# A change to a kernel

A Trainium2 kernel in Tile. Each change is traced through the code before it is run; then its result is given, and at the end why.

## The inputs

From the reference program:

~~~python
D_MODEL = 1024
BATCH = 1
SEQ = 256
DEPTH = 2
N_MIXERS = 2
A_CONFIGS = ((128, 1), (512, 4), (2048, 16))
A_GROUPS = len(A_CONFIGS)
A_HEADS = 16
A_HEAD_DIM = D_MODEL // A_HEADS
A_WIDTH = A_HEADS * A_HEAD_DIM
N_BUCKETS = 32
MAX_DISTANCE = 2048
B_HEADS = 4
B_DK = D_MODEL // 2 // B_HEADS
B_DV = D_MODEL // B_HEADS
B_QK = B_HEADS * B_DK
B_V = B_HEADS * B_DV
B_GATE_RANK = 16
B_TAU = 16.0
B_CHUNK = 64
B_IN = 2 * B_QK + B_V + B_GATE_RANK + B_V
D_FF = 2816
CONV_W = 3
EPS = 1e-6
NEG_INF = -1e30
N_A = (DEPTH + 1) // 2
N_B = DEPTH // 2
kernel_name = "hybrid_dilated_gla_convffn"
_drawn_inputs = setup_inputs
def setup_inputs(seed: int = 0) -> dict:
    key = jax.random.key(seed)
    ks = jax.random.split(key, 24)
    f32 = jnp.float32
    nrm = lambda k, shape, s: jax.random.normal(k, shape, f32) * s
    D = D_MODEL
    return {
        "x": nrm(ks[0], (BATCH, SEQ, D), 1.0),
        "c": nrm(ks[1], (BATCH, D), 1.0),
        "w_in_a": nrm(ks[2], (N_A, D, A_GROUPS * 3 * A_WIDTH), D ** -0.5),
        "w_out_a": nrm(ks[3], (N_A, A_WIDTH, D), A_WIDTH ** -0.5),
        "rel_bias": nrm(ks[4], (N_BUCKETS, A_GROUPS * A_HEADS), 0.5),
        "w_in_b": nrm(ks[5], (N_B, D, B_IN), D ** -0.5),
        "w_gate_b": nrm(ks[6], (N_B, B_GATE_RANK, B_QK), B_GATE_RANK ** -0.5),
        "b_gate_b": nrm(ks[7], (N_B, B_QK), 0.1),
        "gnorm_b": 1.0 + nrm(ks[8], (N_B, B_DV), 0.02),
        "w_out_b": nrm(ks[9], (N_B, B_V, D), B_V ** -0.5),
        "norm_mix": 1.0 + nrm(ks[10], (DEPTH, D), 0.02),
        "norm_ffn": 1.0 + nrm(ks[11], (DEPTH, D), 0.02),
        "w_ada": nrm(ks[12], (DEPTH, D, 6 * D), 0.5 * D ** -0.5),
        "b_ada": nrm(ks[13], (DEPTH, 6 * D), 0.02),
        "w_up": nrm(ks[14], (DEPTH, D, 2 * D_FF), D ** -0.5),
        "conv_w": nrm(ks[15], (DEPTH, CONV_W, 2 * D_FF), CONV_W ** -0.5),
        "conv_b": nrm(ks[16], (DEPTH, 2 * D_FF), 0.02),
        "w_down": nrm(ks[17], (DEPTH, D_FF, D), D_FF ** -0.5),
        "norm_final": 1.0 + nrm(ks[18], (D,), 0.02),
    }
def setup_inputs(seed=0):
    import zlib
    import numpy as np
    out = dict(_drawn_inputs(seed))
    spreads = {}
    factors = {'b_gate_b': 6.001,
     'gnorm_b': 8.0,
     'norm_mix': 6.756,
     'norm_ffn': 6.659,
     'conv_b': 6.834,
     'norm_final': 2.894}
    for name, (base, spread) in spreads.items():
        noise = np.random.default_rng([zlib.crc32(name.encode()), seed]).standard_normal(out[name].shape)
        drawn = base * np.exp(spread * noise) if base else spread * noise
        out[name] = __import__('jax').numpy.asarray(drawn.astype(out[name].dtype))
    for name, factor in factors.items():
        out[name] = (out[name] * factor).astype(out[name].dtype)
    return out
~~~

## The kernel

This version passes the check below.

~~~python
import math
from contextlib import ExitStack, contextmanager
import numpy as np
import concourse.bass as bass
import concourse.tile as tile
from concourse import mybir
from concourse.masks import make_identity
from concourse._compat import with_exitstack
F32 = mybir.dt.float32
EXP_LN = "natural_log_exp_and_others"
F32R = mybir.dt.float32r
U32 = mybir.dt.uint32
AF = mybir.ActivationFunctionType
ALU = mybir.AluOpType
P = 128
D = 1024
T = 256
KT = D // P
E = 64
NPAIR = 8
NG = 3
FF = 2816
NFF = FF // P
NH_B = 4
CH = 64
EPS = 1e-6
NEG = -1e30
CONFIGS = ((128, 1), (512, 4), (2048, 16))
N_BUCKETS = 32
MAX_DISTANCE = 2048
ROWS = ((0, 512), (2, 128), (1, 128))
NROW = 768
KEYS = T + 2 * CH
C_BADA = 0
C_NMIX = C_BADA + 96
C_NFFN = C_NMIX + 16
C_NFIN = C_NFFN + 16
C_BG = C_NFIN + 8
C_GN = C_BG + 4
C_CW = C_GN + 2
C_CB = C_CW + 2 * 3 * 44
C_END = C_CB + 2 * 44
ADA_ORDER = [x for kt in range(KT) for x in ((0, kt), (1, kt))]
ADA_ORDER += [(2, kt) for kt in range(KT)]
ADA_ORDER += [x for kt in range(KT) for x in ((3, kt), (4, kt))]
ADA_ORDER += [(5, kt) for kt in range(KT)]
@with_exitstack
def trunk(ctx: ExitStack, tc: tile.TileContext, I, out):
    nc = tc.nc
    PSUM = bass.MemoryType.PSUM
    const = ctx.enter_context(tc.tile_pool(name="const", bufs=1))
    state = ctx.enter_context(tc.tile_pool(name="state", bufs=1))
    wraw = ctx.enter_context(tc.tile_pool(name="wraw", bufs=4))
    wspl = ctx.enter_context(tc.tile_pool(name="wspl", bufs=3))
    tmp = ctx.enter_context(tc.tile_pool(name="tmp", bufs=3))
    psum = ctx.enter_context(tc.tile_pool(name="psum", bufs=2, space=PSUM))
    dram = ctx.enter_context(tc.tile_pool(name="dram", bufs=1, space=bass.MemoryType.DRAM))
    cycle = iter("pstpstst" * 1000)
    def bank(name="ps", tag=None):
        tag = tag or next(cycle)
        return psum.tile([P, 512], F32, tag=tag, name=name, bufs={"p": 2, "s": 3, "t": 3}[tag])
    mm = nc.tensor.matmul
    def exp_ln_after(last):
        with tc.issue_after(last.ins):
            nc.scalar.preload_act_table_set(EXP_LN)
    c_row = wspl.tile([P, 2048], F32, tag="whi", name="c_row")
    nc.sync.dma_start(c_row[:1, :D], I["c"])
    x_all = state.tile([P, KT, T], F32, name="x_all")
    x = [x_all[:, kt, :] for kt in range(KT)]
    for i in range(2):
        nc.sync.dma_start(x_all[:, 4 * i : 4 * i + 4, :], I["xT"][:, 4 * i : 4 * i + 4, :])
    small = const.tile([P, C_END], F32, name="small")
    nc.sync.dma_start(small[:, :C_CW], I["small"][:, :C_CW])
    def col(at):
        return small[:, at : at + 1]
    ones_d = const.tile([P, P], F32, name="ones_d")
    nc.vector.memset(ones_d, 1.0 / D)
    eps = const.tile([P, 1], F32, name="eps")
    nc.vector.memset(eps, EPS)
    ident = const.tile([P, P], F32, name="ident")
    make_identity(nc, ident)
    c_bc = const.tile([P, D], F32, name="c_bc")
    for n in range(2):
        ps = bank("cb", "t")
        mm(ps, ones_d[:1, :], c_row[:1, 512 * n : 512 * n + 512], start=True, stop=True)
        silu = nc.scalar.activation(c_bc[:, 512 * n : 512 * n + 512], ps, AF.Silu, scale=float(D))
    exp_ln_after(silu)
    mod = {}
    def ada_chunk(l, n, engines="vv"):
        raw = wraw.tile([P, 2048], F32, tag="raw", name="ada_raw")
        nc.sync.dma_start(raw, I["w_ada"][l, n])
        for s in range(2):
            piece, kt = ADA_ORDER[2 * n + s]
            dot = tmp.tile([P, 1], F32, tag="dot", name="dot", bufs=4)
            w = raw[:, D * s : D * s + D]
            if engines[s] == "v":
                nc.vector.tensor_tensor_reduce(
                    w, w, c_bc, op0=ALU.mult, op1=ALU.add, scale=1.0, scalar=0.0, accum_out=dot,
                )
            else:
                nc.gpsimd.tensor_tensor(w, w, c_bc, op=ALU.mult)
                nc.scalar.activation(w, w, AF.Identity, accum_out=dot)
            m = state.tile([P, 1], F32, tag=f"mod{l}{piece}{kt}", name="mod")
            b = col(C_BADA + 48 * l + 8 * piece + kt)
            if piece in (1, 4):
                g = col((C_NMIX if piece == 1 else C_NFFN) + 8 * l + kt)
                sc = tmp.tile([P, 1], F32, tag="sc", name="sc", bufs=4)
                nc.vector.tensor_scalar(sc, dot, b, 1.0, op0=ALU.add, op1=ALU.add)
                nc.vector.tensor_tensor(m, sc, g, op=ALU.mult)
            else:
                nc.vector.tensor_tensor(m, dot, b, op=ALU.add)
            mod[l, piece, kt] = m
    last_load = [None]
    def split(src, n, dmas=1):
        raw = wraw.tile([P, 2048], F32, tag="raw", name="raw")
        for i in range(dmas):
            c = slice(n * i // dmas, n * (i + 1) // dmas)
            last_load[0] = nc.sync.dma_start(raw[:, c], src[:, c])
        hi = wspl.tile([P, 2048], F32R, tag="whi", name="whi")
        lo = wspl.tile([P, 2048], F32R, tag="wlo", name="wlo")
        for i in range(0, n, n // 2):
            c = slice(i, i + n // 2)
            nc.scalar.copy(hi[:, c], raw[:, c])
        for i in range(0, n, n // 2):
            c = slice(i, i + n // 2)
            nc.vector.tensor_tensor(lo[:, c], raw[:, c], hi[:, c].bitcast(F32), op=ALU.subtract)
        return hi, lo
    def mm3(ps, a, b, start, stop):
        mm(ps, a[0], b[0], start=start, stop=False)
        mm(ps, a[0], b[1], start=False, stop=False)
        return mm(ps, a[1], b[0], start=False, stop=stop)
    def hpart(name, dt, n=KT):
        return [state.tile([P, T], dt, tag=f"{name}{k}", name=name) for k in range(n)]
    norm_ops = []
    def rstd_of(squares, n=D, tag=None):
        ps = bank("ms", tag)
        for i, sq in enumerate(squares):
            a = mm(ps[:, :T], ones_d, sq, start=(i == 0), stop=(i == len(squares) - 1))
        ln = tmp.tile([P, T], F32, tag="ln", name="ln", bufs=2)
        nc.scalar.activation(ln, ps[:, :T], AF.Ln, bias=eps[:, 0:1], scale=D / n)
        r = tmp.tile([P, T], F32, tag="rstd", name="rstd", bufs=2)
        norm_ops[:] = a, nc.scalar.activation(r, ln, AF.Exp, scale=-0.5)
        return r
    sums = {}
    def add_square(kt):
        sq = tmp.tile([P, T], F32, tag="sq", name="sq")
        i = nc.scalar.activation(sq, x[kt], AF.Square)
        part = 0 if kt < 3 else 1 if kt < 7 else 2
        if kt in (0, 3, 7):
            sums[part] = sq
        else:
            acc = tmp.tile([P, T], F32, tag="sqacc", name="sqacc")
            (nc.gpsimd if kt < 3 else nc.vector).tensor_tensor(acc, sums[part], sq, op=ALU.add)
            sums[part] = acc
        if kt < 6:
            squared[0] = i
    def shift(pool, columns):
        pad = pool.tile([P, columns], F32, tag=f"pad{len(pads)}", name="pad")
        pads.append(pad)
    pads = []
    shift(state, 16)
    h_hi, h_lo = hpart("hhi", F32R), hpart("hlo", F32R)
    shift(state, 16)
    def by_residue(ap):
        return ap.rearrange("p (i r) -> p r i", r=4)
    def in_order(ap):
        return ap.rearrange("p (r i) -> p i r", r=4)
    def grouped(ap):
        return ap.rearrange("p (r i) -> p r i", r=4)
    def as_tokens(ap):
        return ap.rearrange("p (i r) -> p i r", r=4)
    chain = {}
    squared = [None, None]
    @contextmanager
    def behind(*those):
        with ExitStack() as st:
            for i in those:
                st.enter_context(tc.issue_after(i.ins))
            yield
    def normed(l, sub, r, kt):
        xr = tmp.tile([P, T], F32, tag="xr", name="xr")
        a, sh = mod[l, 3 * sub + 1, kt], mod[l, 3 * sub, kt]
        nc.vector.scalar_tensor_tensor(xr, x[kt], a[:, 0:1], r, op0=ALU.mult, op1=ALU.mult)
        src, hi, lo = xr[:, :], h_hi[kt][:, :], h_lo[kt][:, :]
        if (l, sub) == (0, 0):
            src, hi, lo = by_residue(src), grouped(hi), grouped(lo)
        i = nc.scalar.activation(hi, src, AF.Identity, bias=sh[:, 0:1])
        j = nc.vector.scalar_tensor_tensor(
            lo, src, sh[:, 0:1], hi.bitcast(F32), op0=ALU.add, op1=ALU.subtract
        )
        chain[kt] = chain[7] = i, j
        return h_hi[kt], h_lo[kt]
    def keep_warm(n):
        ps = bank("warm")
        for i in range(n):
            mm(ps[:, :P], ones_d, ones_d, start=True, stop=True)
    def all_normed(l, sub):
        r = rstd_of([sums[0], sums[1], sums[2]])
        with behind(norm_ops[0]):
            keep_warm(6)
        return [normed(l, sub, r, kt) for kt in range(KT)]
    def residual(l, sub, kt, ps):
        g = mod[l, 3 * sub + 2, kt]
        i = nc.vector.scalar_tensor_tensor(x[kt], ps, g[:, 0:1], x[kt], op0=ALU.mult, op1=ALU.add)
        if kt < 6:
            squared[1] = i
    def parts(w, at, n=P):
        return w[0][:, at : at + n], w[1][:, at : at + n]
    tab = const.tile([33, 48], F32, name="tab")
    nc.sync.dma_start(tab[:32, :], I["rel_bias"])
    nc.vector.memset(tab[32:33, :], 1.0)
    oh = wspl.tile([P, 2048], F32, tag="whi", name="oh")
    nc.sync.dma_start(oh[:33, :NROW], I["onehot"])
    rows_d = dram.tile([16, NROW], F32, name="rows_d")
    at_pool = tc.tile_pool(name="att", bufs=2)
    att = at_pool.__enter__()
    rows = att.tile([16, NROW], F32, tag="pt", name="rows")
    def load_bias(u):
        b = att.tile([P, KEYS + 3], F32, tag="bias", name="bias")
        r = rows_d[:, :]
        for hh in range(2):
            own, at = slice(CH * hh, CH * hh + CH), r.offset + (2 * u + hh) * NROW
            nc.sync.dma_start(b[own, 2 * CH :], bass.AP(r.tensor, at, [[4, CH], [1, T + 3]]))
            nc.sync.dma_start(b[own, 0 : 2 * CH].rearrange("p (g x) -> p g x", g=2),
                              bass.AP(r.tensor, at + 512, [[1, CH], [P, 2], [1, CH]]))
        return b[:, :]
    sq = wspl.tile([P, 2048], F32, tag="wlo", name="sq").rearrange("p (k t) -> p k t", k=KT)
    nc.vector.tensor_tensor(sq[:, 0:4, :], x_all[:, 0:4, :], x_all[:, 0:4, :], op=ALU.mult)
    nc.scalar.activation(sq[:, 4:8, :], x_all[:, 4:8, :], AF.Square)
    for n in (4, 2, 1):
        nc.vector.tensor_tensor(sq[:, 0:n, :], sq[:, 0:n, :], sq[:, n : 2 * n, :], op=ALU.add)
    r = rstd_of([sq[:, 0, :]])
    w0, h = [], []
    for kt in range(KT):
        ada_chunk(0, kt)
        h.append(normed(0, 0, r, kt))
        w0.append(split(I["w0"][kt], 15 * P, dmas=1 if kt else 2))
    with behind(*norm_ops):
        at = 0
        for g, n in ROWS:
            ps = bank("rows", "s")
            c = slice(at, at + n)
            mm(ps[:16, :n], tab[:, 16 * g : 16 * g + 16], oh[:33, c], start=True, stop=True)
            nc.scalar.copy(rows[:, c], ps[:16, :n])
            at += n
    with tc.issue_after(last_load[0].ins):
        nc.sync.dma_start(rows_d, rows)
        nc.sync.dma_start(small[:, C_CW:], I["small"][:, C_CW:])
    o_hi, o_lo = [], []
    rest = [(0, n) for n in range(8, 24)] + [(1, n) for n in range(24)]
    def next_ada():
        if rest:
            ada_chunk(*rest.pop(0))
    def attend(u, q, k, v, bias):
        m = tmp.tile([P, 16], F32, tag="m", name="m")
        prob = [att.tile([P, KEYS + 3], F32, tag="prob", name="prob", bufs=6) for _ in range(4)]
        pt = att.tile([P, 4, KEYS], F32, tag="pt", name="pt")
        heads = [slice(E * hh, E * hh + E) for hh in range(2)]
        def shared(s, r):
            n = T + r + r % 2
            for i, (a, b) in enumerate(((0, 0), (1, 0), (0, 1))):
                mm(s[:, 0:n], q[0][a][:, r].rearrange("p a b -> p (a b)"), k[0][b][:, 0:n], start=(i == 0), stop=(i == 2))
        def dilated(s, r):
            own = slice(CH * r, CH * r + CH)
            for g in (1, 2):
                at = T + r + CH * (g - 1)
                for e in heads:
                    mm(s[e, at : at + CH], q[g][e, own], k[g][e, own], start=True, stop=True)
        for h in range(2):
            s = [bank("s", "s") for _ in range(2)]
            shared(s[0], 2 * h)
            dilated(s[0], 2 * h)
            shared(s[1], 2 * h + 1)
            dilated(s[1], 2 * h + 1)
            for i in range(2):
                r = 2 * h + i
                back = bass.AP(bias.tensor, bias.offset + KEYS - 1 + r, [bias.ap[0], [-1, KEYS + r]])
                nc.vector.tensor_tensor_reduce(
                    prob[r][:, 0 : KEYS + r], s[i][:, 0 : KEYS + r], back,
                    op0=ALU.add, op1=ALU.max, scale=1.0, scalar=-3e38, accum_out=m[:, r : r + 1],
                )
        for h in range(2):
            rs = slice(2 * h, 2 * h + 2)
            nc.vector.tensor_scalar(m[:, 4:8][:, rs], m[:, 0:4][:, rs], -1.0, None, op0=ALU.mult)
            for r in (2 * h, 2 * h + 1):
                c = prob[r][:, 0 : KEYS + r]
                nc.scalar.activation(c, c, AF.Exp, bias=m[:, 4 + r : 5 + r], accum_out=m[:, 8 + r : 9 + r])
            nc.vector.reciprocal(m[:, 12:16][:, rs], m[:, 8:12][:, rs])
            for r in (2 * h, 2 * h + 1):
                f = m[:, 12 + r : 13 + r]
                pn = att.tile([P, KEYS], F32, tag="pn", name="pn", bufs=3)
                nc.vector.tensor_scalar(grouped(pn[:, 0:T]), by_residue(prob[r][:, 0:T]), f, None, op0=ALU.mult)
                nc.vector.tensor_scalar(pn[:, T:KEYS], prob[r][:, T + r : KEYS + r], f, None, op0=ALU.mult)
                t = bank("t", "t")
                for j in range(3):
                    c = slice(P * j, P * j + P)
                    nc.tensor.transpose(t[:, c], pn[:, c], ident)
                (nc.vector.tensor_copy if r % 2 else nc.scalar.copy)(pt[:, r, :], t[:, 0:KEYS])
        po = bank("po", "t")
        for n in range(2):
            for hh, e in enumerate(heads):
                mm(grouped(po[e, :T]), v[n][:, e], pt[:, :, P * n + E * hh : P * n + E * hh + E], start=(n == 0), stop=False)
        for r in range(4):
            for hh, e in enumerate(heads):
                at = P * (r % 2) + P + E * hh
                mm(po[e, CH * r : CH * r + CH], v[r // 2][:, at : at + E],
                   pt[:, r, T + E * hh : T + E * hh + E], start=False, stop=(r == 3))
        hi = att.tile([P, T], F32R, tag=f"ohi{u}", name="ohi", bufs=1)
        lo = att.tile([P, T], F32R, tag=f"olo{u}", name="olo", bufs=1)
        src, hv, lv = in_order(po[:, :T]), as_tokens(hi), as_tokens(lo)
        nc.scalar.copy(hv, src)
        nc.vector.tensor_tensor(lv, src, hv.bitcast(F32), op=ALU.subtract)
        o_hi.append(hi)
        o_lo.append(lo)
    def evacuate(q, k, g, pq, pk):
        if g:
            nc.scalar.mul(q[g], pq, 0.125)
            return nc.vector.tensor_copy(k[g], pk)
        qh, ql = q[0]
        for hh in range(2):
            own = slice(E * hh, E * hh + E)
            nc.scalar.mul(qh[own, :, hh, :], grouped(pq[own]), 0.125)
            nc.vector.scalar_tensor_tensor(ql[own, :, hh, :], grouped(pq[own]), 0.125, qh[own, :, hh, :].bitcast(F32),
                                           op0=ALU.mult, op1=ALU.subtract)
        pk = in_order(pk)
        kh, kl = (as_tokens(z[:, 0:T]) for z in k[0])
        nc.scalar.copy(kh, pk)
        return nc.vector.tensor_tensor(kl, pk, kh.bitcast(F32), op=ALU.subtract)
    def by_group(v, pv, n):
        copy = (nc.scalar.copy, nc.vector.tensor_copy)[n]
        top, low = slice(0, CH), slice(CH, P)
        copy(v[top, 0 : 2 * P], pv[top, 0 : 2 * P])
        copy(v[low, :].rearrange("p (g x) -> p g x", g=3)[:, ::2, :], pv[low, 0 : 3 * P].rearrange("p (g x) -> p g x", g=3)[:, ::2, :])
        nc.scalar.copy(v[low, P : 2 * P], pv[top, 2 * P : 3 * P])
        nc.scalar.copy(v[top, 2 * P : 3 * P], pv[low, P : 2 * P])
    q_pair = [[att.tile([P, 4, 2, CH], F32R, tag=f"q0{i}{j}", name="q", bufs=1) for j in range(2)] for i in range(2)]
    for z in q_pair[0] + q_pair[1]:
        nc.gpsimd.memset(z.bitcast(F32), 0.0)
    for u in range(NPAIR):
        with tc.issue_after(last_load[0].ins):
            bias = load_bias(u)
        q = [q_pair[u % 2]]
        k = [[att.tile([P, T + 4], F32R, tag=f"k0{i}", name="k") for i in range(2)]]
        for z in k[0]:
            nc.gpsimd.memset(z[:, T:].bitcast(F32), 0.0)
        for g in (1, 2):
            q.append(att.tile([P, T], F32, tag=f"q{g}", name="q"))
            k.append(att.tile([P, T], F32, tag=f"k{g}", name="k"))
        v = [att.tile([P, NG * P], F32, tag=f"v{t}", name="v") for t in range(2)]
        if u == 0:
            b0 = [bank("pqk", tg) for tg in "ssspp"]
            pqk = [b[:, T * i : T * i + T] for b in b0[:3] for i in range(2)]
            pv = b0[3:]
            b1 = [bank("pqk", "t") for _ in range(3)]
            pqk1 = [b[:, T * i : T * i + T] for b in b1 for i in range(2)]
            for kt in range(KT):
                s, e = kt == 0, kt == KT - 1
                for i in range(2 * NG):
                    mm3(pqk[i][:, :T], parts(w0[kt], P * i), h[kt], s and i % 2 == 0, e and i % 2 == 1)
                wv = parts(w0[kt], 6 * P, NG * P)
                for t in range(2):
                    ht = [y[:, P * t : P * t + P] for y in h[kt]]
                    mm3(pv[t][:, : NG * P], ht, wv, s, e)
                for i in range(2 * NG):
                    mm3(pqk1[i], parts(w0[kt], 9 * P + P * i), h[kt], s and i % 2 == 0, e and i % 2 == 1)
        if u < 2:
            for g in range(NG):
                evacuate(q, k, g, (pqk, pqk1)[u][2 * g], (pqk, pqk1)[u][2 * g + 1])
        else:
            for g in range(NG):
                w = split(I["wqk"][u - 2, g], 2048)
                pqk = bank("pqk", "p")
                pq, pk = pqk[:, :T], pqk[:, T:]
                for kt in range(KT):
                    s, e = kt == 0, kt == KT - 1
                    mm3(pq[:, :T], parts(w, 2 * P * kt), h[kt], s, False)
                    mm3(pk[:, :T], parts(w, 2 * P * kt + P), h[kt], False, e)
                with behind(evacuate(q, k, g, pq, pk)):
                    next_ada()
        if u > 0:
            pv = [bank("pv", "p") for _ in range(2)]
            for half in range(2):
                with behind(*chain[7]):
                    w = split(I["wv"][u - 1, half], 1536)
                for k4 in range(4):
                    kt = 4 * half + k4
                    wv = parts(w, 384 * k4, 384)
                    for t in range(2):
                        ht = [y[:, P * t : P * t + P] for y in h[kt]]
                        mm3(pv[t][:, :384], ht, wv, kt == 0, kt == KT - 1)
        for n in range(2):
            by_group(v[n], pv[n], n)
        attend(u, q, k, v, bias)
        if u == 1:
            for n in range(2):
                next_ada()
    o = list(zip(o_hi, o_lo))
    def project(src, o, l, sub):
        ends = []
        for n in range(4):
            w = split(src[n], 2048)
            ps = [bank("py", "ppst"[n])] * 2
            if n == 3:
                ps[1] = bank("py", "s")
            order = [(kt, i) for kt in range(KT) for i in range(2)]
            if n == 3:
                order.sort(key=lambda x: x[1])
            for kt, i in order:
                with behind(*(ends[n - 2 :][:1] if (n, kt) == (2, 2) else ())):
                    e = mm3(ps[i][:, T * i : T * i + T], parts(w, 2 * P * kt + P * i), o[kt],
                            kt == 0 and (n == 3 or i == 0), kt == KT - 1 and (n == 3 or i == 1))
            ends.append(e)
            for i in range(2):
                residual(l, sub, 2 * n + i, ps[i][:, T * i : T * i + T])
                add_square(2 * n + i)
    project(I["w_out_a"], o, 0, 0)
    at_pool.__exit__(None, None, None)
    def ffn(l):
        h = all_normed(l, 1)
        with tc.tile_pool(name=f"ffn{l}", bufs=2) as pool:
            g_hi = [pool.tile([P, T], F32R, tag=f"ghi{i}", name="ghi", bufs=1) for i in range(NFF)]
            g_lo = [pool.tile([P, T], F32R, tag=f"glo{i}", name="glo", bufs=1) for i in range(NFF)]
            for i in range(NFF):
                with behind(*(squared[:1], chain[3], chain[7])[min(i, 2)]):
                    w = split(I["w_up"][l, i], 2048)
                pab = bank("pab")
                pu = [pab[:, :T], pab[:, T:]]
                for kt in range(KT):
                    for s in range(2):
                        mm3(pu[s][:, :T], parts(w, 2 * P * kt + P * s), h[kt], kt == 0 and s == 0, kt == KT - 1 and s == 1)
                ab = []
                for s in range(2):
                    f = i + NFF * s
                    cw = [col(C_CW + 132 * l + 44 * j + f) for j in range(3)]
                    r = pool.tile([P, T], F32, tag=f"r{s}", name="r")
                    u = pu[s]
                    nc.scalar.activation(r, u[:, :T], AF.Identity, scale=cw[2], bias=col(C_CB + 44 * l + f))
                    nc.vector.scalar_tensor_tensor(r[:, 1:T], u[:, 0 : T - 1], cw[1], r[:, 1:T],
                                                   op0=ALU.mult, op1=ALU.add)
                    nc.vector.scalar_tensor_tensor(r[:, 2:T], u[:, 0 : T - 2], cw[0], r[:, 2:T],
                                                   op0=ALU.mult, op1=ALU.add)
                    ab.append(r)
                sa = pool.tile([P, T], F32, tag="sa", name="sa")
                silu = nc.scalar.activation(sa, ab[0], AF.Silu)
                g32 = pool.tile([P, T], F32, tag="g32", name="g32")
                nc.vector.tensor_tensor(g32, sa, ab[1], op=ALU.mult)
                nc.scalar.copy(g_hi[i], g32)
                nc.vector.tensor_tensor(g_lo[i], g32, g_hi[i].bitcast(F32), op=ALU.subtract)
                if i % (3, 5)[l] == 2 and i < 20:
                    with behind(*chain[7]):
                        next_ada()
            exp_ln_after(silu)
            for f2 in range(0, KT, 2):
                pd = [bank("pd") for _ in range(2)]
                for half, f in ((0, 0), (0, 1), (1, 0), (1, 1)):
                    w = split(I["w_down"][l, f2 + f, half], 11 * P)
                    for j in range(11):
                        i = 11 * half + j
                        mm3(pd[f][:, :T], parts(w, P * j), (g_hi[i], g_lo[i]), i == 0, i == NFF - 1)
                for f in range(2):
                    residual(l, 1, f2 + f, pd[f][:, :T])
                    add_square(f2 + f)
                    if l == 1 and f2 + f < KT - 1:
                        nc.scalar.mul(x[f2 + f], x[f2 + f], col(C_NFIN + f2 + f))
                    if l == 0 and f2 < 6:
                        next_ada()
    ffn(0)
    gl_pool = tc.tile_pool(name="gla", bufs=1)
    gla = gl_pool.__enter__()
    def gt(shape, name, dt=F32, bufs=1, tag=None):
        return gla.tile(shape, dt, tag=tag or name, name=name, bufs=bufs)
    nbg = gt([P, NH_B], "nbg")
    nc.vector.tensor_scalar(nbg, small[:, C_BG : C_BG + 4], -1.0, None, op0=ALU.mult)
    keep = gt([P, NH_B * T], "keep", tag="D")
    nc.gpsimd.memset(keep, 1.0)
    nc.gpsimd.memset(keep.rearrange("p (n c) -> p n c", c=CH)[:, :, 0:1], 0.0)
    h = all_normed(1, 0)
    causal = gt([P, 2, P], "causal")
    nc.sync.dma_start(causal, I["causal"])
    w_g = gt([16, 512], "w_g")
    nc.sync.dma_start(w_g, I["w_gate"])
    glr_copy = []
    def log_gates():
        with behind(*chain[5]):
            w_gl = split(I["w_glr"], 7 * 16 + P)
        ps = bank("glr", "t")
        for kt in range(KT):
            mm3(ps[:, :T], parts(w_gl, 16 * kt), h[kt], kt == 0, kt == KT - 1)
        glr = gt([16, T], "glr")
        glr_copy.append(nc.vector.tensor_copy(glr, ps[:16, :T]))
        nz = gt([P, NH_B * T], "nz", tag="A")
        for hd in range(NH_B):
            ps = bank("z", "sttt"[hd])
            mm(ps[:, :T], w_g[:, P * hd : P * hd + P], glr, start=True, stop=True)
            nc.scalar.activation(nz[:, T * hd : T * hd + T], ps[:, :T], AF.Identity,
                                 scale=-1.0, bias=nbg[:, hd : hd + 1])
        ea = gt([P, NH_B * T], "ea", tag="B")
        nc.scalar.activation(ea, nz, AF.Abs)
        nc.scalar.activation(ea, ea, AF.Exp, scale=-1.0)
        nc.scalar.activation(ea, ea, AF.Ln, bias=1.0)
        sp = gt([P, NH_B * T], "sp", tag="C")
        nc.vector.scalar_tensor_tensor(sp, nz, 0.0, ea, op0=ALU.max, op1=ALU.add)
        cs = gt([P, NH_B * T], "cs")
        nc.vector.tensor_tensor_scan(cs, keep, sp, 0.0, op0=ALU.mult, op1=ALU.add)
        cs3 = cs.rearrange("p (n c) -> p n c", c=CH)
        last = cs3[:, :, CH - 1 : CH]
        e_q, e_k, e_d = (gt([P, NH_B * T], n, tag=t) for n, t in (("e_q", "A"), ("e_k", "B"), ("e_d", "D")))
        nc.scalar.activation(e_q, cs, AF.Exp, scale=-1.0 / 16)
        nc.scalar.activation(e_k, cs, AF.Exp, scale=1.0 / 16)
        dl = gt([P, NH_B * T], "dl", tag="C")
        nc.vector.tensor_tensor(dl.rearrange("p (n c) -> p n c", c=CH), cs3,
                                last.to_broadcast([P, NH_B * 4, CH]), op=ALU.subtract)
        nc.scalar.activation(e_d, dl, AF.Exp, scale=1.0 / 16)
        dec = gt([P, NH_B * 4], "dec")
        nc.scalar.activation(dec, last.rearrange("p n c -> p (n c)"), AF.Exp, scale=-1.0 / 16)
        return e_q, e_k, e_d, dec
    pv = [[bank("pv", tg) for _ in range(2)] for tg in "ps"]
    for n in range(4):
        with behind(*(squared, chain[5], chain[7], glr_copy)[n]):
            w = split(I["w_v_b"][n], 2048)
            if n > 1:
                next_ada()
        for i in range(2):
            kt = 2 * n + i
            for t in range(2):
                ht = [y[:, P * t : P * t + P] for y in h[kt]]
                for s in range(2):
                    mm3(pv[t][s], ht, parts(w, D * i + 512 * s, 512), kt == 0, kt == KT - 1)
        if n == 1:
            e_q, e_k, e_d, dec = log_gates()
    v = [gt([P, D], f"v{t}") for t in range(2)]
    for t in range(2):
        nc.scalar.copy(v[t][:, 0:512], pv[t][0])
        nc.vector.tensor_copy(v[t][:, 512:D], pv[t][1])
    shift(gla, 8)
    o_n = []
    def states(hd):
        w = split(I["w_qk_b"][hd], 2048)
        pqk = bank("pqk", "p")
        pq, pk = pqk[:, :T], pqk[:, T:]
        for kt in range(KT):
            mm3(pq, parts(w, 2 * P * kt), h[kt], kt == 0, False)
            mm3(pk, parts(w, 2 * P * kt + P), h[kt], False, kt == KT - 1)
        c = slice(T * hd, T * hd + T)
        q_t, k_t, k_d = (gt([P, T], nm, bufs=2) for nm in ("q_t", "k_t", "k_d"))
        nc.vector.tensor_tensor(k_d, pk, e_d[:, c], op=ALU.mult)
        nc.vector.scalar_tensor_tensor(q_t, pq, P ** -0.5, e_q[:, c], op0=ALU.mult, op1=ALU.mult)
        nc.vector.tensor_tensor(k_t, pk, e_k[:, c], op=ALU.mult)
        ps = bank("kdt", "t")
        kd = gt([P, T], "kdT", bufs=2)
        for t in range(2):
            c = slice(P * t, P * t + P)
            nc.tensor.transpose(ps[:, c], k_d[:, c], ident)
        nc.scalar.copy(kd, ps[:, :T])
        pa = bank("a", "s")
        for t in range(2):
            c = slice(P * t, P * t + P)
            mm(pa[:, c], k_t[:, c], q_t[:, c], start=True, stop=True)
        a_t = gt([P, 2, P], "a_t", bufs=2)
        nc.gpsimd.memset(a_t, 0.0)
        nc.vector.copy_predicated(a_t, causal.bitcast(U32), pa[:, :T].rearrange("p (a b) -> p a b", a=2))
        vh = slice(T * hd, T * hd + T)
        st = []
        kv = bank("kv", "t")
        for n in range(3):
            t, r = n // 2, slice(CH * (n % 2), CH * (n % 2) + CH)
            d = (kv[:, :T], ps[:, T:], kv[:, T:])[n]
            mm(d, kd[r, P * t : P * t + P], v[t][r, vh], start=True, stop=True)
        for n in range(3):
            d = (kv[:, :T], ps[:, T:], kv[:, T:])[n]
            s = gt([P, T], f"st{n}", bufs=2)
            if n == 0:
                nc.scalar.copy(s, d)
            else:
                nc.vector.scalar_tensor_tensor(s, st[-1], dec[:, 4 * hd + n : 4 * hd + n + 1], d,
                                               op0=ALU.mult, op1=ALU.add)
            st.append(s)
        return q_t, a_t, st
    def output(hd, q_t, a_t, st):
        po = bank("o", "s")
        for et in range(2):
            ev = slice(T * hd + P * et, T * hd + P * et + P)
            for t in range(2):
                d = po[:, T * et + P * t : T * et + P * t + P]
                mm(d, v[t][:, ev], a_t[:, t, :], start=True, stop=False)
                for n in range(2 * t, 2 * t + 2):
                    if n:
                        mm(po[:, T * et + CH * n : T * et + CH * n + CH],
                           st[n - 1][:, P * et : P * et + P], q_t[:, CH * n : CH * n + CH],
                           start=False, stop=(n % 2 == 1))
        sq = gt([P, 2 * T], "osq", bufs=1)
        nc.scalar.activation(sq, po, AF.Square)
        acc = gt([P, T], "oacc", bufs=1)
        nc.vector.tensor_tensor(acc, sq[:, 0:T], sq[:, T : 2 * T], op=ALU.add)
        rr = rstd_of([acc], 256, "s")
        on = gt([P, 2, T], f"on{hd}")
        for et in range(2):
            nc.vector.scalar_tensor_tensor(on[:, et, :], po[:, T * et : T * et + T], col(C_GN + et), rr,
                                           op0=ALU.mult, op1=ALU.mult)
        o_n.append(on)
    r_g = []
    def gate(n):
        w = split(I["w_r_b"][n], 2048)
        pr = bank("pr", "p")
        for kt in range(KT):
            for s in range(2):
                mm3(pr[:, T * s : T * s + T], parts(w, 2 * P * kt + P * s), h[kt],
                    kt == 0 and s == 0, kt == KT - 1 and s == 1)
        if n % 2 == 0:
            r_g.append(gt([P, 4, T], "r4", tag=("C", "cs")[n // 2]))
        nc.scalar.copy(r_g[-1][:, 2 * (n % 2) : 2 * (n % 2) + 2, :], pr.rearrange("p (a b) -> p a b", a=2))
    s0 = states(0)
    s1 = states(1)
    output(0, *s0)
    s2 = states(2)
    output(1, *s1)
    s3 = states(3)
    output(2, *s2)
    gate(0)
    next_ada()
    output(3, *s3)
    for n in range(1, 4):
        gate(n)
        if n < 2:
            next_ada()
    o = []
    for n in range(4):
        r = r_g[n // 2][:, 2 * (n % 2) : 2 * (n % 2) + 2, :]
        with behind(*norm_ops):
            silu = nc.scalar.activation(r, r, AF.Silu)
        for et in range(2):
            i = 2 * n + et
            on = o_n[n][:, et, :]
            nc.vector.tensor_tensor(on, on, r[:, et, :], op=ALU.mult)
            hi, lo = gt([P, T], f"ohi{i}", F32R), gt([P, T], f"olo{i}", F32R)
            last_hi = nc.scalar.copy(hi, on)
            nc.vector.tensor_tensor(lo, on, hi.bitcast(F32), op=ALU.subtract)
            o.append((hi, lo))
    exp_ln_after(last_hi)
    project(I["w_out_b"], o, 1, 0)
    gl_pool.__exit__(None, None, None)
    ffn(1)
    r = rstd_of([sums[0], sums[1], sums[2]])
    for kt in range(2):
        nc.gpsimd.tensor_tensor(x[kt], x[kt], r, op=ALU.mult)
    for kt in range(2, KT - 1):
        nc.vector.tensor_tensor(x[kt], x[kt], r, op=ALU.mult)
    nc.vector.scalar_tensor_tensor(x[7], x[7], col(C_NFIN + 7), r, op0=ALU.mult, op1=ALU.mult)
    for eng, a, b in ((nc.sync, 2, 4), (nc.scalar, 0, 2), (nc.sync, 4, 6), (nc.sync, 6, 8)):
        eng.dma_start(out[a:b].rearrange("k p t -> p k t"), x_all[:, a:b, :])
def _bias_onehot():
    oh = np.zeros((33, NROW), np.float32)
    exact = N_BUCKETS // 2
    at = 0
    for g, size in ROWS:
        window, dilation = CONFIGS[g]
        dist = np.arange(512) - 255 if g == 0 else 4 * (np.arange(P) - 63)
        n = np.maximum(dist, exact).astype(np.float32)
        large = exact + (
            np.log(n / np.float32(exact)) / np.float32(math.log(MAX_DISTANCE / exact)) * np.float32(N_BUCKETS - exact)
        ).astype(np.int32)
        bucket = np.where(dist < exact, dist, np.minimum(large, N_BUCKETS - 1))
        ok = (dist >= 0) & (dist <= window) & (dist % dilation == 0) & (dist < T)
        for j in range(size):
            oh[bucket[j] if ok[j] else 32, at + j] = 1.0 if ok[j] else NEG
        at += size
    return oh
def _laid_out(a):
    A = {}
    def vec(v):
        return v.reshape(-1, P).T
    A["c"] = a["c"]
    A["small"] = np.concatenate(
        [vec(a[n]) for n in ("b_ada", "norm_mix", "norm_ffn", "norm_final", "b_gate_b", "gnorm_b", "conv_w", "conv_b")],
        axis=1,
    )
    A["xT"] = a["x"][0].T.reshape(KT, P, T).transpose(1, 0, 2)
    wa = a["w_ada"].reshape(2, D, 6, KT, P)
    wa = np.stack([wa[:, :, p, k, :] for p, k in ADA_ORDER], axis=1)
    A["w_ada"] = wa.reshape(2, 24, 2, D, P).transpose(0, 1, 4, 2, 3).reshape(2, 24, P, 2 * D)
    A["rel_bias"] = a["rel_bias"]
    A["onehot"] = _bias_onehot()
    w = a["w_in_a"][0].reshape(KT, P, NG, 3, NPAIR, P)
    qk = w[:, :, :, 0:2]
    A["w0"] = np.concatenate(
        [
            qk[:, :, :, :, 0].reshape(KT, P, 6 * P),
            w[:, :, :, 2, 0].reshape(KT, P, 3 * P),
            qk[:, :, :, :, 1].reshape(KT, P, 6 * P),
        ],
        axis=2,
    )
    A["wqk"] = qk[:, :, :, :, 2:].transpose(4, 2, 1, 0, 3, 5).reshape(6, NG, P, 2048)
    A["wv"] = w[:, :, :, 2, 1:].reshape(2, 4, P, NG, 7, P).transpose(4, 0, 2, 1, 3, 5).reshape(7, 2, P, 1536)
    def pairs(w):
        n = w.shape[1] // 256
        return w.reshape(KT, P, n, 256).transpose(2, 1, 0, 3).reshape(n, P, 2048)
    A["w_out_a"] = pairs(a["w_out_a"][0])
    A["w_out_b"] = pairs(a["w_out_b"][0])
    wu = a["w_up"].reshape(2, KT, P, 2, NFF, P)
    A["w_up"] = wu.transpose(0, 4, 2, 1, 3, 5).reshape(2, NFF, P, 2048)
    wd = a["w_down"].reshape(2, 2, 11, P, KT, P)
    A["w_down"] = wd.transpose(0, 4, 1, 3, 2, 5).reshape(2, KT, 2, P, 11 * P)
    wb = a["w_in_b"][0]
    A["w_qk_b"] = wb[:, 0:1024].reshape(KT, P, 2, NH_B, P).transpose(3, 1, 0, 2, 4).reshape(NH_B, P, 2048)
    A["w_v_b"] = wb[:, 1024:2048].reshape(4, 2, P, D).transpose(0, 2, 1, 3).reshape(4, P, 2 * D)
    A["w_glr"] = wb[:, 2048:2064].reshape(KT, P, 16).transpose(1, 0, 2).reshape(P, KT * 16)
    A["w_glr"] = np.pad(A["w_glr"], ((0, 0), (0, P - 16)))
    A["w_r_b"] = pairs(wb[:, 2064:])
    A["w_gate"] = a["w_gate_b"][0]
    s, t = np.arange(P)[:, None], np.arange(P)[None, :]
    A["causal"] = np.stack([(s // CH == t // CH) & (s <= t)] * 2, axis=1).astype(np.float32)
    return {k: np.ascontiguousarray(v) for k, v in A.items()}
def build(arrays):
    import concourse.bacc as bacc
    nc = bacc.Bacc("TRN2", target_bir_lowering=False, num_devices=1)
    I = {
        k: nc.dram_tensor(f"in_{k}", v.shape, mybir.dt.from_np(v.dtype), kind="ExternalInput").ap()
        for k, v in arrays.items()
    }
    out = nc.dram_tensor("out_y", (KT, P, T), F32, kind="ExternalOutput").ap()
    with tile.TileContext(nc, schedule_with_timeline_sim=True) as tc:
        trunk(tc, I, out)
    return nc
def kernel(**inputs):
    from concourse.bass_utils import run_bass_kernel_spmd
    arrays = _laid_out({k: np.asarray(v) for k, v in inputs.items()})
    nc = build(arrays)
    r = run_bass_kernel_spmd(nc, [{f"in_{k}": v for k, v in arrays.items()}], core_ids=[0])
    y = r.results[0]["out_y"]
    return np.ascontiguousarray(y.reshape(D, T).T.reshape(1, T, D))
~~~

## The check

Each version is built for the chip and then run in the instruction-level simulator with its race detector on. The run must end, and the outputs must be finite and agree with the reference within bounds. A version can fail by a data race, a semaphore race, a deadlock, NaN or inf, wrong values, a read of memory that it has not written, or a refusal by the build. The simulator fills memory that was never written with NaN and refuses most reads of bytes that still belong to an earlier tile. Tile gives a tile its slot at its first write; tiles of one tag take their slots in the order in which the code first writes them, while other ready work may be reordered; a deadlock over slots is found when the kernel is built.

## Change 1, to the kernel above

~~~diff
--- before.py
+++ after.py
@@ -130,7 +130,7 @@
         mm(ps, a[0], b[1], start=False, stop=False)
         return mm(ps, a[1], b[0], start=False, stop=stop)
     def hpart(name, dt, n=KT):
-        return [state.tile([P, T], dt, tag=f"{name}{k}", name=name) for k in range(n)]
+        return [state.tile([P, T + 32], dt, tag=f"{name}{k}", name=name) for k in range(n)]
     norm_ops = []
     def rstd_of(squares, n=D, tag=None):
         ps = bank("ms", tag)
@@ -181,7 +181,7 @@
         xr = tmp.tile([P, T], F32, tag="xr", name="xr")
         a, sh = mod[l, 3 * sub + 1, kt], mod[l, 3 * sub, kt]
         nc.vector.scalar_tensor_tensor(xr, x[kt], a[:, 0:1], r, op0=ALU.mult, op1=ALU.mult)
-        src, hi, lo = xr[:, :], h_hi[kt][:, :], h_lo[kt][:, :]
+        src, hi, lo = xr[:, :], h_hi[kt][:, 0:T], h_lo[kt][:, 0:T]
         if (l, sub) == (0, 0):
             src, hi, lo = by_residue(src), grouped(hi), grouped(lo)
         i = nc.scalar.activation(hi, src, AF.Identity, bias=sh[:, 0:1])
@@ -189,16 +189,46 @@
             lo, src, sh[:, 0:1], hi.bitcast(F32), op0=ALU.add, op1=ALU.subtract
         )
         chain[kt] = chain[7] = i, j
-        return h_hi[kt], h_lo[kt]
-    def keep_warm(n):
-        ps = bank("warm")
-        for i in range(n):
-            mm(ps[:, :P], ones_d, ones_d, start=True, stop=True)
-    def all_normed(l, sub):
+        return h_hi[kt][:, 0:T], h_lo[kt][:, 0:T]
+    TS = T + 2
+    for z in h_hi + h_lo:
+        nc.gpsimd.memset(z[:, T:].bitcast(F32), 0.0)
+    early, scaled = {}, {}
+    def shift_columns(l, sub):
+        for kt in range(KT):
+            hi, lo = (z[kt][:, T : T + 1] for z in (h_hi, h_lo))
+            nc.scalar.copy(hi, mod[l, 3 * sub, kt])
+            nc.vector.tensor_tensor(lo, mod[l, 3 * sub, kt], hi.bitcast(F32), op=ALU.subtract)
+    def scale(l, sub, kt):
+        a, hi, lo = mod[l, 3 * sub + 1, kt], h_hi[kt][:, 0:T], h_lo[kt][:, 0:T]
+        i = nc.scalar.activation(hi, x[kt], AF.Identity, scale=a[:, 0:1])
+        j = nc.vector.scalar_tensor_tensor(lo, x[kt], a[:, 0:1], hi.bitcast(F32), op0=ALU.mult, op1=ALU.subtract)
+        scaled[kt] = i, j
+    def load_early(kt, first, second):
+        if kt == 4:
+            with behind(*scaled[2]):
+                early[0] = split(first, 2048)
+        if kt == 6:
+            with behind(*scaled[6]):
+                early[1] = split(second, 2048)
+    def all_normed(l, sub, tag):
+        ps = [bank("early", tag) for _ in range(2)]
+        def products(tiles):
+            for kt in tiles:
+                for s in range(2):
+                    mm3(ps[s][:, 0:TS], parts(early[0], 2 * P * kt + P * s), (h_hi[kt][:, 0:TS], h_lo[kt][:, 0:TS]),
+                        kt == 0, kt == KT - 1)
+        products(range(2))
         r = rstd_of([sums[0], sums[1], sums[2]])
         with behind(norm_ops[0]):
-            keep_warm(6)
-        return [normed(l, sub, r, kt) for kt in range(KT)]
+            products(range(2, KT))
+        def whole(s, out):
+            dot = tmp.tile([P, 1], F32, tag="dot", name="dot", bufs=4)
+            nc.scalar.copy(dot, ps[s][:, T : T + 1])
+            nc.vector.tensor_tensor(out, ps[s][:, 0:T], r, op=ALU.mult)
+            nc.scalar.activation(out, out, AF.Identity, bias=dot[:, 0:1])
+            return out
+        return [normed(l, sub, r, kt) for kt in range(KT)], whole
     def residual(l, sub, kt, ps):
         g = mod[l, 3 * sub + 2, kt]
         i = nc.vector.scalar_tensor_tensor(x[kt], ps, g[:, 0:1], x[kt], op0=ALU.mult, op1=ALU.add)
@@ -397,6 +427,7 @@
     o = list(zip(o_hi, o_lo))
     def project(src, o, l, sub):
         ends = []
+        shift_columns(l, 1)
         for n in range(4):
             w = split(src[n], 2048)
             ps = [bank("py", "ppst"[n])] * 2
@@ -413,19 +444,27 @@
             for i in range(2):
                 residual(l, sub, 2 * n + i, ps[i][:, T * i : T * i + T])
                 add_square(2 * n + i)
+                scale(l, 1, 2 * n + i)
+                load_early(2 * n + i, I["w_up"][l, 0], I["w_up"][l, 1])
     project(I["w_out_a"], o, 0, 0)
     at_pool.__exit__(None, None, None)
     def ffn(l):
-        h = all_normed(l, 1)
+        h, whole = all_normed(l, 1, "p")
         with tc.tile_pool(name=f"ffn{l}", bufs=2) as pool:
             g_hi = [pool.tile([P, T], F32R, tag=f"ghi{i}", name="ghi", bufs=1) for i in range(NFF)]
             g_lo = [pool.tile([P, T], F32R, tag=f"glo{i}", name="glo", bufs=1) for i in range(NFF)]
             for i in range(NFF):
-                with behind(*(squared[:1], chain[3], chain[7])[min(i, 2)]):
-                    w = split(I["w_up"][l, i], 2048)
-                pab = bank("pab")
-                pu = [pab[:, :T], pab[:, T:]]
-                for kt in range(KT):
+                w = early.get(i)
+                if i > 1:
+                    with behind(*chain[7]):
+                        w = split(I["w_up"][l, i], 2048)
+                if i == 0:
+                    with behind(*chain[7]):
+                        pu = [whole(s, pool.tile([P, T], F32, tag="u", name="u")) for s in range(2)]
+                else:
+                    pab = bank("pab")
+                    pu = [pab[:, :T], pab[:, T:]]
+                for kt in range(KT if i else 0):
                     for s in range(2):
                         mm3(pu[s][:, :T], parts(w, 2 * P * kt + P * s), h[kt], kt == 0 and s == 0, kt == KT - 1 and s == 1)
                 ab = []
@@ -450,6 +489,8 @@
                     with behind(*chain[7]):
                         next_ada()
             exp_ln_after(silu)
+            if l == 0:
+                shift_columns(1, 0)
             for f2 in range(0, KT, 2):
                 pd = [bank("pd") for _ in range(2)]
                 for half, f in ((0, 0), (0, 1), (1, 0), (1, 1)):
@@ -462,8 +503,11 @@
                     add_square(f2 + f)
                     if l == 1 and f2 + f < KT - 1:
                         nc.scalar.mul(x[f2 + f], x[f2 + f], col(C_NFIN + f2 + f))
-                    if l == 0 and f2 < 6:
-                        next_ada()
+                    if l == 0:
+                        scale(1, 0, f2 + f)
+                        load_early(f2 + f, I["w_r_b"][0], I["w_v_b"][0])
+                        if f2 < 6:
+                            next_ada()
     ffn(0)
     gl_pool = tc.tile_pool(name="gla", bufs=1)
     gla = gl_pool.__enter__()
@@ -474,7 +518,7 @@
     keep = gt([P, NH_B * T], "keep", tag="D")
     nc.gpsimd.memset(keep, 1.0)
     nc.gpsimd.memset(keep.rearrange("p (n c) -> p n c", c=CH)[:, :, 0:1], 0.0)
-    h = all_normed(1, 0)
+    h, whole = all_normed(1, 0, "t")
     causal = gt([P, 2, P], "causal")
     nc.sync.dma_start(causal, I["causal"])
     w_g = gt([16, 512], "w_g")
@@ -516,10 +560,17 @@
         return e_q, e_k, e_d, dec
     pv = [[bank("pv", tg) for _ in range(2)] for tg in "ps"]
     for n in range(4):
-        with behind(*(squared, chain[5], chain[7], glr_copy)[n]):
-            w = split(I["w_v_b"][n], 2048)
-            if n > 1:
-                next_ada()
+        if n == 0:
+            w = early[1]
+            with behind(*chain[7]):
+                r_g = [gt([P, 2, T], "r2")]
+                for s in range(2):
+                    whole(s, r_g[0][:, s, :])
+        else:
+            with behind(*((), chain[5], chain[7], glr_copy)[n]):
+                w = split(I["w_v_b"][n], 2048)
+                if n > 1:
+                    next_ada()
         for i in range(2):
             kt = 2 * n + i
             for t in range(2):
@@ -598,7 +649,6 @@
             nc.vector.scalar_tensor_tensor(on[:, et, :], po[:, T * et : T * et + T], col(C_GN + et), rr,
                                            op0=ALU.mult, op1=ALU.mult)
         o_n.append(on)
-    r_g = []
     def gate(n):
         w = split(I["w_r_b"][n], 2048)
         pr = bank("pr", "p")
@@ -606,9 +656,10 @@
             for s in range(2):
                 mm3(pr[:, T * s : T * s + T], parts(w, 2 * P * kt + P * s), h[kt],
                     kt == 0 and s == 0, kt == KT - 1 and s == 1)
-        if n % 2 == 0:
-            r_g.append(gt([P, 4, T], "r4", tag=("C", "cs")[n // 2]))
-        nc.scalar.copy(r_g[-1][:, 2 * (n % 2) : 2 * (n % 2) + 2, :], pr.rearrange("p (a b) -> p a b", a=2))
+        if n < 3:
+            r4 = gt([P, 4, T], "r4", tag=("C", "cs")[n - 1])
+            r_g[n:] = [r4[:, 2 * i : 2 * i + 2, :] for i in range(2)]
+        nc.scalar.copy(r_g[n], pr.rearrange("p (a b) -> p a b", a=2))
     s0 = states(0)
     s1 = states(1)
     output(0, *s0)
@@ -616,16 +667,16 @@
     output(1, *s1)
     s3 = states(3)
     output(2, *s2)
-    gate(0)
+    gate(1)
     next_ada()
     output(3, *s3)
-    for n in range(1, 4):
+    for n in range(2, 4):
         gate(n)
-        if n < 2:
+        if n < 3:
             next_ada()
     o = []
     for n in range(4):
-        r = r_g[n // 2][:, 2 * (n % 2) : 2 * (n % 2) + 2, :]
+        r = r_g[n]
         with behind(*norm_ops):
             silu = nc.scalar.activation(r, r, AF.Silu)
         for et in range(2):
~~~

### Trace

1. Hunks in order.
- `hpart`: the sixteen `h_hi`/`h_lo` tiles (pool `state`, one slot each) grow from 256 to 288 columns.
- `normed` writes and returns columns 0:T only.
- `keep_warm` goes. GpSimd zeroes columns T:288. New helpers are `shift_columns` (column T), `scale` (columns 0:T), `load_early` (tags `raw`, `whi`, `wlo`), and `all_normed` with two `early` banks, `products` over TS = 258 columns, and `whole`.
- `project` calls `shift_columns(l, 1)` first, then `scale` and `load_early` per tile.
- `ffn`: early banks on tag p; i=0 uses `whole` (tag `u`), i=1 uses `early[1]`.
- `shift_columns(1, 0)` comes before the down-projection; `scale(1, 0, ·)` and `load_early` of `w_r_b[0]`, `w_v_b[0]` sit inside it.
- GLA: early banks on tag t; `r2` is filled by `whole` at n=0.
- `gate` assigns `r_g[n:]`; calls become gate(1), (2), (3); the reader uses `r_g[n]`.

2. Arithmetic. `normed` gives x·a·r + sh. `products` gives W·(x·a) in columns 0:256, W·sh in column 256 and zero in column 257 from the memset. `whole` multiplies by `r` and adds column 256. `r` is per token and equal on all partitions, so this equals W·h. `parts(early[0], 2*P*kt + P*s)` matches the layout of both `w_up` and `pairs`.

3. Do the `mod` entries exist when traced? Attention pops `rest` twice at u=1 and 18 times for u=2..7. That is all 16 layer-0 chunks plus layer-1 chunks 0..3, so `project(…,0,0)` has pieces 3 and 4. In `ffn(0)`, `i % 3 == 2 and i < 20` fires at 2, 5, 8, 11, 14 and 17, giving chunks 4..9. Chunks 0..7 hold pieces 0 and 1, ready for `shift_columns(1, 0)`. The down loop pops six (10..15), the value loop two (16, 17), and the gates two (18, 19). Pieces 3 and 4 lie in chunks 12..19 and are complete before `project(…,1,0)`. `ffn(1)` pops at 2, 7, 12 and 17 for piece 5. Every key is present.

4. Overwrites of `h`. In `project` the old `h` has no later reader: attention is traced already, and the gates come before the second `project`. In the down-projection all up-matmuls come first. `normed` rewrites 0:T after `products` in trace order, and Tile orders that write after the reads. Column T is rewritten only after the previous `products` has been traced. `early` is overwritten at kt 4 and 6 before each use, and `scaled[2]` and `scaled[6]` are set beforehand.

5. Weight slots, `whi`/`wlo` three each. In `project` the order is W0, W1, W2, E0 (kt=4), W3, E1 (kt=6). E0 takes W0's slot, W3 takes W1's, and E1 takes W2's, each released by matmuls that need nothing later. E0 is released by `products`, E1 by i=1, and i=2 takes the next free slot.
In the down loop, group f2=4 makes four splits, then E0. Group f2=6 makes four splits that rotate through the two remaining slots, then E1. In GLA, E0 is released by `products`. The split at n=1 and `w_gl` follow; their predecessors are released by matmuls that need nothing later. No cycle forms.

6. PSUM in `ffn`, tag p with two slots. `project` uses p at n=0 and n=1, both released by the residuals. The early banks then hold both slots until `whole`. `rstd_of` draws from `cycle`: would a "p" there wait on `whole`, which needs `r`? Counting draws of "pstpstst":
- The first `rstd_of` is index 0 (p).
- Every attention and `project` bank is tagged, so it draws nothing.
- `ffn(0)`'s "ms" is index 1 (s), which is safe.
- 21 `pab` banks take indices 2..22, and eight `pd` banks take 23..30.
- GLA's "ms" is index 31; 31 mod 8 = 7 (t).
- GLA's other banks are tagged.
- `ffn(1)`'s "ms" is index 32; 32 mod 8 = 0, which is "p".

7. Following index 32. In `ffn(1)`, `all_normed(1, 1, "p")` makes `ps = [bank("early", tag) for _ in range(2)]`. `products(range(2))` writes both banks at kt=0, before `rstd_of` writes "ms". Tiles of one tag are first written in code order, so both p slots are taken. The third p tile, "ms", needs a release. An early bank is released only after `nc.vector.tensor_tensor(out, ps[s][:, 0:T], r, op=ALU.mult)`. `r` comes from the Ln and Exp of "ms". So "ms" waits for a slot, the slot waits for `whole`, and `whole` waits for "ms". This cycle holds on every schedule.

8. Checking the count. In the passing version: rstd 0; ms 1 and warm 2; 22 `pab` at 3..24; `pd` at 25..32; ms 33 and warm 34; ms 35. The change removes two warm draws and one `pab` before that point: 35 − 3 = 32. The `rstd_of([acc], 256, "s")` calls in `output` pass a tag and draw nothing. Index 32 stands.

9. PSUM in GLA, earlier in the kernel. Early banks take two t slots and "ms" the third, released after Ln. `pv` takes two p and two s slots. `whole` runs at n=0 and frees both t banks before `glr` and the `z` banks at n=1; `z` for hd=0 takes the third s slot. At `ffn(0)` i=2, `pab` is index 3 (p), which waits only on `whole` at i=0. Neither place blocks.

10. Gates. `r_g = [r2]`. gate(1) sets `r_g[1:]` to two halves of a tag-C tile and writes `r_g[1]`. gate(2) replaces `r_g[2:]` with a `cs`-tag tile and writes `r_g[2]`; gate(3) writes `r_g[3]`. The unwritten half of the first tile is dropped and never read. `dl` and `cs` are released in `log_gates`.

11. Operands and space. The 258-column output fits a 512-column bank with an even count. Each group has its own bank and `start` at kt=0. `whole` reads one PSUM input on VectorE. The memset goes through an F32 view in SBUF, which GpSimd may write. The Trainium skill does not say whether a one-column F32R write by ScalarE is refused. Growth per partition is 2 KiB in `state`, 2 KiB for `u` and 2 KiB for `r2`. A rough attention-phase total is about 29 state, 7 const, 80 weights, 13 tmp and 57 att, near 186 KiB against about 208.

12. Weighing. The data paths, `mod` order, weight slots and gate indexing close. The slot cycle of step 7 is certain: three p tiles, two slots, and the third is needed to free the first two. A refusal for space or an F32R operand is possible but not shown by the code. The forecast is a deadlock over PSUM slots in `ffn(1)`, found at build.

Verdict before the run: it deadlocks (chance of passing: 4 in 100).

### Result

The version deadlocked.

~~~text
DeadlockException: Deadlock detected!
Tile ms_7654 (needed by I-7655, InstMatmult from kernel.py::138) is waiting for a slot of tag 'p' of pool 'psum' (bufs=2); all of that tag's slots are held by early_7640, early_7641.
Tile raw_8087 (needed by I-8088, InstDMACopy from kernel.py::118) is waiting for a slot of tag 'raw' (without tag= or offset=, a tile's tag is its name) of pool 'wraw' (bufs=4); all of that tag's slots are held by ada_raw_7935, raw_7864, raw_7945, raw_8016.
If the tiles on a line above must be live at the same time, raise bufs= for their tag or give some of them another tag.
  line 779, in kernel: nc = build(arrays)
  line 773, in build: with tile.TileContext(nc, schedule_with_timeline_sim=True) as tc:
~~~

## Trying a fix

Step 7 found it: ms_7654 is the `ffn(1)` "ms" bank, and early_7640 and early_7641 hold both p slots. The raw_8087 line is likely a consequence. The sum needs a tag with a slot free; s serves every `all_normed` call, independent of the draw count.

~~~diff
--- before.py
+++ after.py
@@ -220,5 +220,5 @@
                         kt == 0, kt == KT - 1)
         products(range(2))
-        r = rstd_of([sums[0], sums[1], sums[2]])
+        r = rstd_of([sums[0], sums[1], sums[2]], tag="s")
         with behind(norm_ops[0]):
             products(range(2, KT))
~~~

Early banks use p or t, so the sum on s no longer needs a slot that `whole` must free. In GLA, `pv` takes two s slots after it, and Ln frees its slot for `z`. Two draws vanish: later `pab` and `pd` banks shift tags, but wait only on earlier readers; the final sum draws index 59, a p, with no early banks alive. A fault hidden behind the deadlock, in values or races, remains possible. Chance of passing: 84 in 100.

The patched version passed the check.

The pass confirms that with `ms` on s the build closes and the results agree; the patched version was not run on a chip. It cures the fault and keeps every part of the change, at the price of fixing one tag. "Two draws vanish" is false: three `all_normed` calls stop drawing, which takes the final sum to index 59. That call stays untagged, safely, with no early bank held.

## Why change 1 failed

A tag cannot hold more live tiles than its `bufs`: that follows from `bank` and the message. The untagged call also stands in the original kernel, where no bank was held until `r` existed, so a `p` slot could come free wherever the rotation stood.

On a chip. The build stops while the instructions are being ordered, so no program exists and nothing reaches a chip.

The trace in hindsight. Steps 6 and 7 decided it: the count of untagged draws and the wait that follows from it hold. Step 8's recount, 35 − 3 = 32, holds as well.

Step 11 left open a refusal for space or for the one-column F32R write, and its space total was a rough estimate. Its figure of 57 for `att` is too low: the tiles of that pool, each taken `bufs` times, come to about 71 KiB. The patched version keeps the wider `hpart` tiles, `u`, `r2` and `shift_columns`, and it passed, which settles both doubts for the check. The trace named no second fault, and no run showed one; it did not foresee the `raw` line of the message.

To carry over. When a change holds tiles until a later result exists, check the tag of every tile that result needs against `bufs`. Where tags come from a rotating sequence, recount the draws at each call site after banks are added or removed.
